# A change to a kernel

A Trainium2 kernel in raw Bass. Each change is traced through the code before it is run; then its result is given, and at the end why.

## The inputs

From the reference program:

~~~python
D_MODEL = 1024
BATCH = 1
SEQ = 1024
DEPTH = 1
CHUNK = 64
HEAD_DIM = 64
SB_HEADS = D_MODEL // 4 // HEAD_DIM
SB_WIDTH = SB_HEADS * HEAD_DIM
SB_BLOCK = 128
LRU_WIDTH = D_MODEL // 2
LRU_BLOCKS = 8
LRU_BLOCK_DIM = LRU_WIDTH // LRU_BLOCKS
LRU_C = 8.0
CONV_WIDTH = 4
SWA_HEADS = D_MODEL // 4 // HEAD_DIM
SWA_KV_HEADS = 2
SWA_GROUP = SWA_HEADS // SWA_KV_HEADS
SWA_WIDTH = SWA_HEADS * HEAD_DIM
SWA_KV_WIDTH = SWA_KV_HEADS * HEAD_DIM
WINDOW = 128
WINDOW_CHUNKS = WINDOW // CHUNK
REL_BUCKETS = 32
REL_MAX_DIST = 128
D_MIX = SB_WIDTH + LRU_WIDTH + SWA_WIDTH
D_IN = 3 * SB_WIDTH + 2 * LRU_WIDTH + SWA_WIDTH + 2 * SWA_KV_WIDTH
D_FF = 4 * D_MODEL
EPS = 1e-6
NEG_INF = -1e30
kernel_name = "hymba_style_sb_rglru_swa_encoder"
_drawn_inputs = setup_inputs
def setup_inputs(seed: int = 0) -> dict:
    key = jax.random.key(seed)
    ks = jax.random.split(key, 20)
    f32 = jnp.float32
    L = DEPTH
    def nrm(k, shape, scale):
        return jax.random.normal(k, shape, f32) * scale
    def gain(k, shape):
        return 1.0 + 0.05 * jax.random.normal(k, shape, f32)
    a0 = jax.random.uniform(ks[10], (L, LRU_WIDTH), f32, 0.9, 0.999)
    return {
        "x": jax.random.normal(ks[0], (BATCH, SEQ, D_MODEL), f32),
        "g_pre_mix": gain(ks[1], (L, D_MODEL)),
        "w_in": nrm(ks[2], (L, D_MODEL, D_IN), D_MODEL ** -0.5),
        "conv_w": nrm(ks[3], (L, CONV_WIDTH, LRU_WIDTH), CONV_WIDTH ** -0.5),
        "conv_b": nrm(ks[4], (L, LRU_WIDTH), 0.01),
        "lru_wa": nrm(ks[5], (L, LRU_BLOCKS, LRU_BLOCK_DIM, LRU_BLOCK_DIM), LRU_BLOCK_DIM ** -0.5),
        "lru_ba": nrm(ks[6], (L, LRU_WIDTH), 0.01),
        "lru_wx": nrm(ks[7], (L, LRU_BLOCKS, LRU_BLOCK_DIM, LRU_BLOCK_DIM), LRU_BLOCK_DIM ** -0.5),
        "lru_bx": nrm(ks[8], (L, LRU_WIDTH), 0.01),
        "lru_lambda": jnp.log(a0) - jnp.log1p(-a0),
        "swa_sinks": nrm(ks[9], (L, SWA_HEADS), 0.5),
        "rel_bias": nrm(ks[11], (REL_BUCKETS, SWA_HEADS), 0.5),
        "g_group": gain(ks[12], (L, D_MIX)),
        "w_out": nrm(ks[13], (L, D_MIX, D_MODEL), D_MIX ** -0.5),
        "g_post_mix": gain(ks[14], (L, D_MODEL)),
        "g_pre_mlp": gain(ks[15], (L, D_MODEL)),
        "w_ff_in": nrm(ks[16], (L, D_MODEL, D_FF), D_MODEL ** -0.5),
        "w_ff_out": nrm(ks[17], (L, D_FF, D_MODEL), D_FF ** -0.5),
        "g_post_mlp": gain(ks[18], (L, D_MODEL)),
    }
def setup_inputs(seed=0):
    import zlib
    import numpy as np
    out = dict(_drawn_inputs(seed))
    spreads = {}
    factors = {'lru_ba': 41.591, 'lru_bx': 29.392, 'swa_sinks': 200.0}
    for name, (base, spread) in spreads.items():
        noise = np.random.default_rng([zlib.crc32(name.encode()), seed]).standard_normal(out[name].shape)
        drawn = base * np.exp(spread * noise) if base else spread * noise
        out[name] = __import__('jax').numpy.asarray(drawn.astype(out[name].dtype))
    for name, factor in factors.items():
        out[name] = (out[name] * factor).astype(out[name].dtype)
    return out
~~~

## The kernel

This version passes the check below. Parts that the changes do not touch are left out, as marked.

~~~python
import math
from contextlib import ExitStack
import numpy as np
import concourse.bass as bass
from concourse import mybir
F32 = mybir.dt.float32
F32R = mybir.dt.float32r
U32 = mybir.dt.uint32
ALU = mybir.AluOpType
ACT = mybir.ActivationFunctionType
AX_X = mybir.AxisListType.X
P = 128
BANK = 512
S = 1024
# ... lines 15 to 27 left out
TOK = S // P
# ... lines 29 to 31 left out
IN_COLS = [768, 1024, 1280, 1536, 0, 256, 1792, 2048, 512]
N_IN = len(IN_COLS)
# ... lines 34 to 41 left out
A_SLOTS, B_SLOTS = 3, 4
# ... lines 43 to 54 left out
def encoder_layer(nc, x, w_in, lru_wa, lru_wx, swa_sinks, rel_bias, w_out, g_post_mix, w_ff_in,
# ... lines 56 to 58 left out
    with ExitStack() as ctx:
        K = 1024
        base = (nc.sbuf_base + 31) // 32 * 32
        ACT_AT, W_AT, STAGE_AT, Y_AT, X_AT, WORK_AT, CONST_AT = (
# ... lines 63 to 94 left out
        b_op = at("b_op", [P, B_SLOTS, 2, 2, BANK], W_AT + 8 * K, F32R)
        a_op = at("a_op", [P, A_SLOTS, 2, 2, BANK], ACT_AT, F32R)
# ... lines 97 to 148 left out
        ps = ctx.enter_context(nc.psum_tensor("ps", [P, 8, BANK], F32))
# ... lines 150 to 196 left out
        y_ready, y_added = sem("y_ready"), sem("y_added")
# ... lines 198 to 203 left out
        a_hi_ready, a_lo_ready, b_hi_ready, b_lo_ready = (
            sem("a_hi_ready"), sem("a_lo_ready"), sem("b_hi_ready"), sem("b_lo_ready"))
# ... lines 206 to 223 left out
                return xr[:, 8 + n, :]
            return y[:, 2 * min(g - 4, 2) + n, :]
        sq_t = [y[:, 0, :], y[:, 1, :]]
        sk_t = [y[:, 2, :], y[:, 3, :]]
        sv_t = [y[:, 4, :], y[:, 5, :]]
        cq_t = y[:, 6:8, :].rearrange("p i n -> p (i n)")
        ck_t, cv_t = xr[:, 8, :], xr[:, 9, :]
        o_t = [work[:, 0, :], work[:, 1, :], *[xr[:, 4 + c, :] for c in range(LRU_TILES)],
               work[:, 2, :], work[:, 3, :]]
        def w_slot(t, slot, kind):
            v = t[:, slot, :]
            return (v.rearrange("p (k n) -> p k n", k=KD) if kind == "in"
                    else v.rearrange("p (k n) -> p k n", k=OUT_K))
        MIX_SETS = ((0, 1), (2, 3), (4, 5), (6, 7))
        N_ROOTS = 1 + len(MIX_SETS)
        BY_TENSOR = {0: 0, 1: 2, 2: 4}
        FINAL = (3, 4, 5, 6, 7)
        GAINED = ((0, 0), (1, 0), (2, 0), (3, 0), (4, 1), (5, 1), (0, 1), (1, 1), (2, 1), (3, 1),
                  (6, 1), (7, 1), (4, 0), (5, 0), (6, 0), (7, 0))
        def gains_of(i):
            return 1 + max(GAINED.index((i, c)) for c in range(2))
        def gained_rows(i):
            return y_gained[(0, 1, 0, 2)[i // 2]][:, i % 2, :]
        def h_rows(i):
            return y[:, i, :] if i < 6 else gained_rows(i)
        DVE_TURNS = (5, 7, 9, 11)
        def turned_bank(t):
            return t if t < 4 else 4 + t % 4
        def turns_off(eng, t):
            by_dve = sum(u <= t for u in DVE_TURNS)
            eng.wait_ge(ut_by_act, t + 1 - by_dve)
            if by_dve:
                eng.wait_ge(ut_by_dve, by_dve)
        def turn_off(eng, t):
            by_dve = sum(u <= t for u in DVE_TURNS)
            if t in DVE_TURNS:
# ... lines 260 to 267 stand in the diff
        ROUNDED = (1, 2, 3, 0)
        Y0 = 6 * TOK
        CONV_AFTER = tuple(8 + 6 * c for c in range(LRU_TILES))
        GATES_AFTER = tuple(f + 2 for f in CONV_AFTER)
        INPUT_AFTER = tuple(f + 3 for f in CONV_AFTER)
        SCAN_AFTER = tuple(f + 4 for f in CONV_AFTER)
        def banks_out(n):
            return TOK * (n if n <= 2 else 2 * n - 2)
        def tile_copied(g, n):
            return 4 * g + 3 + n
        def slot_free(eng, g):
            if 2 <= g < N_IN + 2:
                eng.wait_ge(proj_ready, 4 * (g - 1))
            elif g >= N_IN + 2:
                eng.wait_ge(y_ready, banks_out(g - 1 - N_IN))
        UNITS = [(p, t) for p, ts in ((0, (7, 6, 5, 4, 0, 1, 2, 3)), (1, (4, 5, 6, 7, 3, 2, 1, 0)))
                 for t in ts]
        HEADS = 2 * len(UNITS)
        CHAIN = 4
        LEAD = 3
        def keys(n):
            return P * (UNITS[n // 2][1] + 1)
        def pieces(n):
            return -(-keys(n) // BANK)
        def win_piece(h, c=0):
            return 2 * h + c
        def piece(n, c=0):
            return 8 + sum(pieces(m) for m in range(n)) + c
        def piece_bank(i):
            return 4 + (i if i < 4 else i % 2)
        def turned_slot(i):
            return wt_slots[i % 3]
        WINDOW_ROWS = 2
        FILL_UNITS = (0, 1, 2, 3, 6, 7, 8, 9, 10, 11, 12, 13)
        N_EARLY = WINDOW_ROWS + len(FILL_UNITS)
        SUM_UNIT, SPREAD_UNIT = 4, 8
# ... lines 304 to 312 left out
        LAST_BANKS = 4 * ((N_PRODUCTS - 1) % 2)
# ... lines 314 to 353 left out
        def _(sp):
            def half_granule(dst, src, piece, slot):
                if not (isinstance(piece, int) and piece < 2):
                    sp.wait_ge(w_lo_ready, piece - 1)
                sp.dma_start(dst, src).then_inc(stage_loaded[slot], 16)
# ... lines 359 to 416 left out
            for m, w in enumerate((lru_wa, lru_wx)):
# ... lines 418 to 421 left out
            for g in range(3, N_IN):
                load_in(g, w_in[0], IN_COLS[g])
            for n in range(2):
                load_out(N_IN + n, w_out[0], (2 * P, 4 * P), 512 * n)
            load_out_by_group(N_IN + 2, w_out[0], 0)
            load_out_by_group(N_IN + 3, w_out[0], 512)
# ... lines 428 to 449 left out
            sp.wait_ge(y_ready, 2 * TOK)
            sp.dma_start(wq21[:, :, :], block_of(0, 1, 0)).then_inc(wq_loaded[2], 16)
            for i in range(TOK):
                if i == 4:
                    sp.dma_start(wq12[:, :, :], block_of(0, 0, 1)).then_inc(wq_loaded[1], 16)
                if i == 6:
                    sp.wait_ge(y_ready, Y0)
# ... lines 457 to 484 left out
        def _(pool):
# ... lines 486 to 511 left out
            def sum_squares(grp, tiles):
                pool.wait_ge(grp_sq, sum(len(x) for x in GROUPS[:grp + 1]))
# ... lines 514 to 538 left out
            pool.wait_ge(w_lo_ready, 2 * (N_IN + N_OUT))
# ... lines 540 to 546 left out
        def _(pe):
# ... lines 548 to 588 left out
            def token_major(slot, a_hi, a_lo, s, ks, bank, first=0, last=OUT_K - 1):
                whi, wlo = w_slot(w_hi, slot, "out"), w_slot(w_lo, slot, "out")
# ... lines 591 to 615 left out
            def group_sums(grp, bank, squares):
                pe.wait_ge(sq_summed, grp + 1)
# ... lines 618 to 622 left out
            def square_turns(grp, squares):
                pe.wait_ge(sq_summed, grp + 1)
                for i in range(TOK):
                    mm = nc.tensor.transpose(ps[:, SQUARE_BANKS[grp][i // 4], P * (i % 4):P * (i % 4 + 1)],
# ... lines 627 to 658 left out
            for g in range(1, N_IN):
                pe.wait_ge(w_lo_ready, 2 * (g + 1))
                for half in range(HALVES):
                    for n in range(2):
# ... lines 663 to 669 left out
                        if f == 4 * N_IN - 1:
# ... lines 671 to 685 left out
                        if f == 4 * N_IN - 4:
                            window_scores(0)
                        if f == 4 * N_IN - 3:
                            pe.wait_ge(proj_copied, 4 * N_IN - 3)
# ... lines 690 to 736 left out
            def scores(u):
                p, t = UNITS[u]
                if u == 0:
                    pe.wait_ge(proj_copied, 4 * N_IN)
# ... lines 741 to 777 left out
            def recurrent_out(n, ks=range(OUT_K)):
                g, s = divmod(n, TOK)
                if s == 0 and ks[0] == 0:
                    pe.wait_ge(w_lo_ready, 2 * (N_IN + g + 1))
# ... lines 782 to 792 left out
                mm = token_major((N_IN + g) % 2, f_hi, f_lo, s, ks, bank_out(n))
                if ks[-1] == OUT_K - 1:
                    mm.then_inc(y_ready, 1)
# ... lines 796 to 820 left out
                if u in FILL_UNITS:
                    recurrent_out(row_of(u), range(2, OUT_K))
                if u == SUM_UNIT:
                    square_turns(1, win_sq[:, 0, :])
            recurrent_out(N_EARLY, range(1))
            weighted(len(UNITS) - 1)
            recurrent_out(N_EARLY, range(1, OUT_K))
            for n in range(N_EARLY + 1, 2 * TOK):
                recurrent_out(n)
            def turn_hidden_inputs(ts):
                for t in ts:
                    half, k = divmod(t, KD)
                    pe.wait_ge(hn_ready, 4 * (half + 1))
                    if t < 4:
                        pe.wait_ge(grp_var, 3)
                    elif t < 8:
                        pe.wait_ge(y_added, added_to(Y0))
                    else:
                        turn_off(pe, t - 4)
                    for i in range(4):
                        mm = nc.tensor.transpose(ps[:, turned_bank(t), P * i:P * (i + 1)],
                                                 h_rows(4 * half + i)[:, P * k:P * (k + 1)],
                                                 ident[:, :])
                    mm.then_inc(xt_ready, 1)
            for e, (s, g) in enumerate(OUT_ORDER):
                n = 2 * TOK + 2 * e
                if e == 0:
                    pe.wait_ge(o_copied, 4)
                if s == 0:
                    pe.wait_ge(w_lo_ready, 2 * (N_IN + g + 1))
                for i, k in enumerate((2, 0)):
                    pe.wait_ge(mix_lo, 6 + 2 * i)
                    if n + i >= N_EARLY + 4:
                        pe.wait_ge(y_added, added_to(n + i - 3))
                    token_major((N_IN + g) % 2, act_hi, act_lo, s, (k, k + 1), bank_out(n + i),
# ... lines 856 to 866 stand in the diff
                                    (stat[:, 0, k, cols], stat[:, 1, k, cols]),
                                    (mov[:, 0, k, :], mov[:, 1, k, :]),
                                    fresh and kk == 0 and k == 0, kk == 1 and k == 1, True)
            TURNS_AT = ({4: (4,), 5: (5,), 6: (6,), 7: (7,)},
                        {2: (8,), 3: (9,), 4: (10,), 5: (11,), 6: (12,), 7: (13,)})
            def product(s, i):
                n = PRODUCTS * s + i
                last = n == N_PRODUCTS - 1
                for kk in range(2):
                    pe.wait_ge(a_lo_ready, 2 * n + kk + 1)
                    pe.wait_ge(b_lo_ready, 2 * n + kk + 1)
                    if kk == 0 and n >= 2:
                        if act_reads(n - 1):
                            pe.wait_ge(act_evicted, act_reads(n - 1))
                        if dve_reads(n - 1):
                            pe.wait_ge(dve_evicted, dve_reads(n - 1))
                    if last:
                        continue
                    for k in range(2):
                        for t in range(4):
                            if n == 0:
                                turn_hidden_inputs(TURNS_AT[kk].get(4 * k + t, ()))
                                if kk == 0 and k == 0:
                                    turn_off(pe, t)
                            elif n == 1 and kk == 0 and k == 0:
                                turn_off(pe, 2 * KD - 4 + t)
                            mm = half_product(s, n, kk, k, t, i in FRESH)
                            if kk == 1 and k == 1 and t % 2:
                                mm.then_inc(product_done, 1)
                    if kk == 0:
                        mm.then_inc(half_done, 1)
                if last:
                    for t in range(4):
                        for kk in range(2):
                            for k in range(2):
# ... lines 902 to 918 left out
        def _(act):
# ... lines 920 to 924 left out
            def round_weights(s, slot):
                nc.scalar.copy(w_hi[:, slot, 1024 * s:1024 * (s + 1)], stage[:, s, :])\
                    .then_inc(w_hi_ready, 1)
            def split_hi(g, slot):
                slot_free(act, g)
                for s in range(2):
                    if s and g >= N_IN + 2:
                        act.wait_ge(window_w_loaded, 32 * (g - N_IN - 1))
                    else:
                        act.wait_ge(stage_loaded[s], 16 * (g + 1))
                    round_weights(s, slot)
# ... lines 936 to 951 left out
            def spread_copy():
                act.wait_ge(rs_spread, 1)
                for half in range(2):
                    ins = nc.scalar.copy(rs_row[:, BANK * half:BANK * (half + 1)],
                                         ps[:, 5 + 2 * half, :])
                ins.then_inc(rs_row_ready, 1)
            def group_rsqrt(grp):
                cols = slice(TOK * grp, TOK * (grp + 1))
                act.wait_ge(grp_var, grp + 1)
                after(nc.scalar.activation(ln_var[:, cols], var[:, cols], ACT.Ln))
                nc.scalar.activation(rs0[:, cols], ln_var[:, cols], ACT.Exp, scale=-0.5)\
                    .then_inc(grp_rs0, 1)
# ... lines 964 to 970 left out
            def round_quarter(q):
                s, odd = divmod(q, 2)
                act.wait_ge(stage_loaded[s] if odd else quarter_loaded[s], 16)
                nc.scalar.copy(w_hi[:, 0, BANK * q:BANK * (q + 1)],
# ... lines 975 to 987 left out
            nc.scalar.copy(rel_row, ps[0:4, 4, 0:REL_SPAN + 1]).then_inc(rel_copied, 1)
# ... lines 989 to 1034 left out
            for g in range(N_IN):
                if g == 2:
                    act.wait_ge(band_ready, 1)
                    by_head = ps[:, 5, :].rearrange("p (v a k) -> p v a k", v=2, a=2)
                    for a in range(2):
                        rows = slice(HEAD * a, HEAD * (a + 1))
                        nc.scalar.copy(bias_band[rows, :].rearrange("p (v k) -> p v k", v=2),
# ... lines 1042 to 1045 left out
                if g == N_IN - 2:
# ... lines 1047 to 1049 left out
                if g == N_IN - 1:
# ... lines 1051 to 1058 left out
            def window_value_copies():
                act.wait_ge(cv_turned, 1)
                act.wait_ge(proj_ready, 4 * N_IN)
                for b in range(2):
                    nc.scalar.copy(cvtok[:, 4 * b:4 * b + 4, :], ps[:, 6 + b, :]).then_inc(cv_copied, 1)
# ... lines 1064 to 1074 left out
            def recurrent_row(n):
                g, s = divmod(n, TOK)
                act.wait_ge(y_ready, n + 1)
# ... lines 1078 to 1082 left out
            def window_copies(h):
                if h == 3:
                    act.wait_ge(win_out, 2)
                for c in range(2):
                    act.wait_ge(turned_ready, win_piece(h, c) + 1)
                    nc.scalar.copy(turned_slot(h)[:, BANK * c:BANK * (c + 1)],
                                   ps[:, piece_bank(win_piece(h, c)), :]).then_inc(turned_copied, 1)
            def window_output(part, half):
                n = 2 * part + half
                act.wait_ge(win_out, n + 1)
                nc.scalar.copy(work[:, 2:4, 2 * P * n:2 * P * (n + 1)]
# ... lines 1094 to 1113 left out
            def turned_copies(n):
# ... lines 1115 to 1118 left out
                for c in range(pieces(n)):
                    stop = min(BANK * (c + 1), keys(n))
                    act.wait_ge(turned_ready, piece(n, c) + 1)
                    nc.scalar.copy(turned_slot(n + 4)[:, BANK * c:stop],
# ... lines 1123 to 1127 left out
            def output_copy(chain):
                p, half = chain // 2, 1 - chain % 2
                act.wait_ge(pv_done, CHAIN * (chain + 1))
                nc.scalar.copy(o_t[p][:, BANK * half:BANK * (half + 1)], ps[:, 6, :])\
# ... lines 1132 to 1134 left out
            group_rsqrt(0)
# ... lines 1136 to 1151 left out
            for n in range(HEADS):
# ... lines 1153 to 1174 left out
                if n == SPLIT_HEADS[0]:
                    split_hi(N_IN + 1, (N_IN + 1) % 2)
                if n == SPLIT_HEADS[1]:
                    split_hi(N_IN + 2, N_IN % 2)
            nc.scalar.preload_act_table_set("natural_log_exp_and_others")
            output_copy(len(UNITS) // CHAIN - 1)
            group_rsqrt(1)
# ... lines 1182 to 1186 left out
            split_hi(N_IN + 3, (N_IN + 1) % 2)
            group_rsqrt(2)
# ... lines 1189 to 1201 left out
            def turned(ts):
                for t in ts:
                    half, k = divmod(t, KD)
                    act.wait_ge(xt_ready, t + 1)
                    nc.scalar.activation(ut[half][:, k, :], ps[:, turned_bank(t), :], ACT.Copy,
                                         scale=g_pre_mlp_c[:, k:k + 1]).then_inc(ut_by_act, 1)
# ... lines 1208 to 1212 left out
                    if i in (P1, P2, P4):
                        name, t = {P1: ("f11", f11), P2: ("f12", f12), P4: ("f22", f22)}[i]
                        act.wait_ge(f_ready, f_count(s, name))
                    else:
                        name, t = {P6: ("S2", f11), P5: ("S1", f21), P7: ("S3", a_sum),
                                   P3: ("S4", f12)}[i]
                        act.wait_ge(sums_ready, sum_count(s, name))
                    return t[:, ks, :]
                if i in (P1, P2, P4):
                    first = 4 * (i != P1) + 2 * kk
                    half = int(i == P4)
                    if s == 0:
                        turns_off(act, KD * half + first + 1)
                    return ut[half][:, first:first + 2, :]
                if i == P5:
                    act.wait_ge(sums_ready, 3)
                    return ut[1][:, ks, :]
                name, t = {P6: ("S2", a_sum), P7: ("S3", f21), P3: ("S4", a_sum)}[i]
                if s == 0 and i == P6 and kk == 0:
                    act.wait_ge(half_summed, 2)
                else:
                    act.wait_ge(sums_ready, sum_count(s, name))
                return t[:, ks, :]
            def b_source(s, i, kk):
                ks = slice(2 * kk, 2 * kk + 2)
                if i in (P1, P2, P3):
                    block, t = {P1: (0, wq11), P2: (2, wq21), P3: (3, wq22)}[i]
                    act.wait_ge(wq_loaded[block], 16 * (s + 1))
                else:
                    name, t = {P6: ("T2", wq11), P5: ("T1", w_sum), P7: ("T3", wq12),
                               P4: ("T4", wq21)}[i]
                    act.wait_ge(sums_ready, sum_count(s, name))
                return t[:, ks, :]
            def round_a(n, kk):
                half = 2 * n + kk
# ... lines 1248 to 1260 stand in the diff
                    round_b(n, kk)
            def evict(n):
                s, i = divmod(n, PRODUCTS)
                if i not in (P1, P6, P5, P4) or s % 2 and s > 1:
                    return
                if s == 1 and i == P1:
                    for t in range(6, TOK):
                        act.wait_ge(h_stored[t], 16)
                if s % 2 == 0 and i == P1 and s:
                    act.wait_ge(a_lo_ready, halves(s - 1, P4))
                    act.wait_ge(sums_ready, sum_count(s - 1, "T1"))
                if s % 2 == 0 and i == P4:
                    act.wait_ge(a_lo_ready, halves(s, P7))
                for pair in range(2):
                    act.wait_ge(product_done, 2 * n + pair + 1)
                    ts = slice(2 * pair, 2 * pair + 2)
                    if s % 2:
                        first = 2 * pair + (0 if i in (P1, P6) else 4)
                        c = 0 if i in (P1, P4) else 1
                        dst = y[:, first:first + 2, BANK * c:BANK * (c + 1)]
                    else:
                        dst = {P1: f11, P6: f12, P5: f22, P4: f21}[i][:, ts, :]
                    b = 4 * (n % 2) + 2 * pair
                    if s % 2 == 0 and i == P4:
                        nc.scalar.activation(dst, ps[:, b:b + 2, :], ACT.Relu)\
                            .then_inc(act_evicted, 1)
                    else:
                        nc.scalar.copy(dst, ps[:, b:b + 2, :]).then_inc(act_evicted, 1)
                if s % 2 == 0 and i == P4:
                    act.wait_ge(act_evicted, act_reads(n + 1))
                    nc.scalar.activation(f21[:, :, :], f21[:, :, :], ACT.Square)\
                        .then_inc(f_ready, 1)
            n_relu = [0]
            def relu_squared(s, i):
                f = {P2: f11, P7: f22, P3: f12}[i]
                act.wait_ge(dve_evicted, dve_reads(PRODUCTS * s + i + 1))
                n_relu[0] += 1
                nc.scalar.activation(f[:, :, :], f[:, :, :], ACT.Relu).then_inc(f_relu, 1)
                act.wait_ge(f_relu, n_relu[0])
                nc.scalar.activation(f[:, :, :], f[:, :, :], ACT.Square).then_inc(f_ready, 1)
            mix_squares(0)
            mix_squares(1)
            mix_root(0)
            mix_squares(2)
            scaled(0)
            scaled(1)
            mix_squares(3)
            mix_root(1)
            mix_squares(4)
            scaled(2)
# ... lines 1311 to 1329 stand in the diff
            turned((12, 13, 14, 15))
            round_operands(1, [1])
            SQUARES_AT = {1: (6,), 2: (7,), 3: (0,), 4: (1,), 5: (2,), 6: (3,), 7: (4,), 8: (5,)}
            def late_squares(i, c, total):
                n_squares[0] += 1
                act.wait_ge(sumsq_ready, n_squares[0] - 1)
                src = (y[:, i, BANK * c:BANK * (c + 1)] if total is sumsq_b or i < 4
                       else ps[:, LAST_BANKS + i - 4, :])
                nc.scalar.activation(junk_late[:, BANK * c:BANK * (c + 1)], src, ACT.Square,
                                     accum_out=total[:, i:i + 1]).then_inc(sumsq_ready, 1)
            def seed(i, bank):
                nc.scalar.copy(ps[:, bank:bank + 2, :].rearrange("p b n -> p (b n)"),
                               h_back[0][:, i, :]).then_inc(h_seeded, 1)
            last = PRODUCTS * (STAGES - 1)
            for n in range(N_PRODUCTS):
                s, i = divmod(n, PRODUCTS)
                if n:
                    evict(n - 1)
                    if n + 1 < N_PRODUCTS:
                        round_operands(n + 1)
                    for t in SQUARES_AT.get(n, ()):
                        scaled_squares(t)
                if s % 2 == 0 and i in (P6, P3, P4):
                    relu_squared(s, i - 1 if i != P6 else P2)
                if n == last + P7:
                    act.wait_ge(a_lo_ready, halves(STAGES - 1, P7))
                    act.wait_ge(dve_evicted, dve_reads(last + P2 + 1))
                    for i in range(4):
                        late_squares(i, 0, sumsq_b)
                if n == last + P3:
                    act.wait_ge(dve_evicted, dve_reads(last + P7 + 1))
                    for i in range(4, TOK):
                        late_squares(i, 1, sumsq_b)
            act.wait_ge(sumsq_ready, n_squares[0])
            def last_squares(i):
                act.wait_ge(product_done, 2 * (N_PRODUCTS - 1) + i - 3)
# ... lines 1366 to 1398 left out
            for i, bank in BY_TENSOR.items():
                act.wait_ge(sums_in_banks, i + 1)
                nc.scalar.copy(y[:, i, :], ps[:, bank:bank + 2, :].rearrange("p b n -> p (b n)"))\
                    .then_inc(out_by_act, 1)
        @block.vector
        def _(dve):
# ... lines 1405 to 1409 left out
            def rest_weights(g, s, slot):
                dve.wait_ge(w_hi_ready, 2 * g + s + 1)
                cols = slice(1024 * s, 1024 * (s + 1))
                nc.vector.tensor_tensor(w_lo[:, slot, cols], stage[:, s, :],
                                        w_hi[:, slot, cols].bitcast(F32), ALU.subtract)\
                    .then_inc(w_lo_ready, 1)
            def split_lo(g, slot):
                for s in range(2):
                    rest_weights(g, s, slot)
# ... lines 1419 to 1431 left out
            def group_variance(grp, bank):
                cols = slice(TOK * grp, TOK * (grp + 1))
                dve.wait_ge(grp_sum, grp + 1)
                nc.vector.tensor_scalar(var[:, cols], ps[:, bank, 0:TOK],
                                        1.0 / (P * len(GROUPS[grp])), EPS, ALU.mult, ALU.add)\
                    .then_inc(grp_var, 1)
            def turned_variance(grp):
                cols = slice(TOK * grp, TOK * (grp + 1))
                dve.wait_ge(grp_sum, grp + 1)
                for half, bank in enumerate(SQUARE_BANKS[grp]):
                    first = TOK * grp + 4 * half
                    ins = nc.vector.tensor_reduce(
                        var[:, first:first + 4],
                        ps[:, bank, :].rearrange("p (i k) -> p i k", k=P), AX_X, ALU.add)
                after(ins)
                nc.vector.tensor_scalar(var[:, cols], var[:, cols],
                                        1.0 / (P * len(GROUPS[grp])), EPS, ALU.mult, ALU.add)\
                    .then_inc(grp_var, 1)
            def group_rsqrt(grp):
                dve.wait_ge(grp_rs0, grp + 1)
                newton(slice(TOK * grp, TOK * (grp + 1))).then_inc(grp_rstd, 1)
                dve.wait_ge(grp_rstd, grp + 1)
# ... lines 1454 to 1477 left out
            split_lo(1, 1)
# ... lines 1479 to 1532 left out
            def copy_scaled(g, half, n):
                dve.wait_ge(proj_ready, 4 * g + 2 * half + n + 1)
                toks = slice(BANK * half, BANK * (half + 1))
                src = ps[:, proj_bank(g, n, half), :]
                scale = SCALE if g in (4, CQ) else 1.0
                if g != CQ:
                    ins = nc.vector.scalar_tensor_tensor(
                        out=proj_tile(g, n)[:, toks], in0=src, scalar=scale, in1=rs_row[:, toks],
                        op0=ALU.mult, op1=ALU.mult)
                else:
                    own = cq_t[HEAD * n:HEAD * (n + 1), S * half:S * (half + 1)]\
                        .rearrange("p (c a q) -> p a c q", a=2, q=CHUNK)
                    for a in range(2):
                        rows = slice(HEAD * a, HEAD * (a + 1))
                        ins = nc.vector.scalar_tensor_tensor(
                            out=own[:, a], in0=src[rows, :].rearrange("p (c q) -> p c q", q=CHUNK),
# ... lines 1549 to 1605 left out
            for g in range(N_IN):
                for half in range(HALVES):
                    for n in range(2):
# ... lines 1609 to 1618 left out
                        if f == 4 * N_IN - 4:
# ... lines 1620 to 1626 left out
                        if f == 4 * N_IN - 3:
# ... lines 1628 to 1632 left out
                        if f == 4 * N_IN - 2:
                            rest_recurrent(2)
                            rest_recurrent(3)
                if g < N_IN - 1:
                    split_lo(g + 2, g % 2)
# ... lines 1638 to 1645 left out
                                             backward(sb_mask, S - keys(n) + 1, keys(n) - 1),
                                             1.0, ALU.mult, ALU.max).then_inc(left_scanned, 1)
                dve.wait_ge(left_scanned, n + 1)
                dve.wait_ge(beta_masked, n + 1)
                nc.vector.tensor_tensor(w[:, 0:keys(n) - 1], w[:, 0:keys(n) - 1],
                                        left[:, 1:keys(n)], ALU.mult).then_inc(w_ready, 1)
            group_rsqrt(0)
            shift_v()
            window_norm(2)
            window_norm(3)
            value_copies(0)
            def recurrent_row(n):
                g, s = divmod(n, TOK)
                dve.wait_ge(y_ready, n + 1)
                dst = (y_early if s < 4 else y)[:, s, BANK * g:BANK * (g + 1)]
                nc.vector.tensor_scalar(dst, ps[:, bank_out(n), :], rstd[:, s:s + 1], None,
                                        ALU.mult).then_inc(y_added, 1)
            dve.wait_ge(tables_ready, 2)
            for n in range(HEADS):
                u, a = divmod(n, 2)
                stick(n)
                if n == 0:
                    value_copies(1)
                if n - CHAIN in MIX_HEADS:
                    k = MIX_HEADS.index(n - CHAIN)
                    rest_group(4 + k, 6 + k, act_hi, act_lo, 2 + k)
                if n == SPLIT_HEADS[0] + CHAIN:
                    split_lo(N_IN + 1, (N_IN + 1) % 2)
                if n == SPLIT_HEADS[1] + CHAIN:
                    split_lo(N_IN + 2, N_IN % 2)
                if n == 2 * SUM_UNIT + 5:
                    turned_variance(1)
            left = list(range(N_EARLY, 2 * TOK))
            for k in range(2):
                rest_group(6 + k, k, act_hi, act_lo, k)
# ... lines 1681 to 1687 stand in the diff
                    dve.wait_ge(xb_loaded[j // 2], 64)
                rsqrt(slice(tiles[0], tiles[-1] + 1), 2 + j)
                for i in tiles:
                    if i < TOK - 1:
                        dve.wait_ge(y_gain_done, i + 1)
                    else:
                        dve.wait_ge(last_gained, 1)
                    nc.vector.scalar_tensor_tensor(
                        out=y[:, i, :], in0=gained_rows(i), scalar=rstd[:, i:i + 1],
                        in1=x_again[:, i, :] if i < 4 else work[:, i - 4, :],
                        op0=ALU.mult, op1=ALU.add).then_inc(h_ready, 1)
            def gained_last():
                i = TOK - 1
                dve.wait_ge(y_added, mixed(i))
                nc.vector.tensor_tensor(gained_rows(i), y[:, i, :], rs_row[:, :], ALU.mult)\
                    .then_inc(last_gained, 1)
            def mix_rows(e, grps=(1, 2)):
                s, g = OUT_ORDER[e]
                cols = slice(BANK * (g % 2), BANK * (g % 2 + 1))
                for grp in grps:
                    n = 2 * TOK + 2 * e + grp - 1
                    dve.wait_ge(y_ready, n + 1)
                    if e == 0 and grp == 1:
# ... lines 1711 to 1719 stand in the diff
                        in1=(y_early if grp == 1 and s < 4 else y)[:, s, cols],
                        op0=ALU.mult, op1=ALU.add).then_inc(y_added, 1)
            def turned(ts):
                for t in ts:
                    half, k = divmod(t, KD)
                    dve.wait_ge(xt_ready, t + 1)
                    nc.vector.tensor_scalar(ut[half][:, k, :], ps[:, turned_bank(t), :],
                                            g_pre_mlp_c[:, k:k + 1], None, ALU.mult)\
                        .then_inc(ut_by_dve, 1)
            def a_source(s, i, kk):
                ks = slice(2 * kk, 2 * kk + 2)
                if s % 2:
                    return {P1: f11, P2: f12, P6: f11, P5: f21, P7: a_sum, P3: f12,
                            P4: f22}[i][:, ks, :]
                if i in (P1, P2, P4):
                    first = 4 * (i != P1) + 2 * kk
                    return ut[int(i == P4)][:, first:first + 2, :]
# ... lines 1737 to 1750 stand in the diff
                nc.vector.tensor_tensor(slot[:, 1], src, slot[:, 0].bitcast(F32),
                                        ALU.subtract).then_inc(b_lo_ready, 1)
            def rest_operands(n, kks=range(2)):
                if n == N_PRODUCTS:
                    return
                for kk in kks:
                    rest_a(n, kk)
                    rest_b(n, kk)
            def block_sum(s, name):
                u11, u12, u21, u22 = ut[0][:, 0:4], ut[0][:, 4:8], ut[1][:, 0:4], ut[1][:, 4:8]
                if name[0] == "T":
                    out, a, b = {"T1": (w_sum, wq12, wq11), "T2": (wq11, wq22, w_sum),
                                 "T3": (wq12, wq22, wq12), "T4": (wq21, wq21, wq11)}[name]
                    for block in {"T1": (0, 1), "T2": (3,), "T3": (), "T4": ()}[name]:
                        dve.wait_ge(wq_loaded[block], 16 * (s + 1))
                    if name != "T1":
                        dve.wait_ge(sums_ready, sum_count(s, "T2" if name == "T4" else "T1"))
                elif s % 2:
                    out, a, b = {"S1": (f21, f21, f22), "S2": (f11, f21, f11),
                                 "S3": (a_sum, f22, f11), "S4": (f12, f12, f11)}[name]
                    if name == "S1":
                        dve.wait_ge(f_ready, f_count(s, "f21"))
                    else:
                        dve.wait_ge(sums_ready, sum_count(s, "S1" if name == "S2" else "S2"))
                else:
                    out, a, b = {"S1": (u21, u21, u22), "S2": (a_sum, u21, u11),
                                 "S3": (f21, u22, a_sum), "S4": (a_sum, u12, a_sum)}[name]
                    if name == "S1":
                        turns_off(dve, 2 * KD - 1)
                    else:
                        dve.wait_ge(sums_ready, 3 if name == "S2" else sum_count(s, "S2"))
                nc.vector.tensor_tensor(out[:, :, :], a[:, :, :], b[:, :, :],
                                        ALU.add if name == "S1" else ALU.subtract)\
                    .then_inc(sums_ready, 1)
            def first_sum(name, kk):
# ... lines 1786 to 1814 left out
                           P3: (0, 1), P4: (1, 0)}[i]
                if s == 1:
                    if i in (P1, P6, P5, P4):
                        return
                    copied = {P2: P1, P7: P5, P3: P6}[i]
                    dve.wait_ge(act_evicted, act_reads(PRODUCTS * s + copied + 1))
                elif s == 3 and i == P4:
                    dve.wait_ge(act_evicted, act_reads(PRODUCTS * (s - 1)))
                dve.wait_ge(dve_evicted, n_evicted[0])
                for pair in range(2):
                    dve.wait_ge(product_done, 2 * n + pair + 1)
                    first = 4 * half + 2 * pair
                    added(y[:, first:first + 2, BANK * c:BANK * (c + 1)],
                          4 * (n % 2) + 2 * pair)
                    if s == STAGES - 1 and i == P7:
                        n_evicted[0] += 1
                        banks = ps[:, LAST_BANKS + 2 * pair:LAST_BANKS + 2 * pair + 2, :]
                        nc.vector.tensor_tensor(banks, banks, y[:, first:first + 2, 0:BANK],
                                                ALU.add).then_inc(dve_evicted, 1)
            def evict(n):
                s, i = divmod(n, PRODUCTS)
                if s % 2:
                    evict_output(n, s, i)
                else:
                    evict_hidden(n, s, i)
            n_gained = [0]
            def gained_half(i, c):
                assert GAINED[n_gained[0]] == (i, c)
                n_gained[0] += 1
                cols = slice(BANK * c, BANK * (c + 1))
                src = y[:, i, cols]
                if i >= 4 and c == 0:
                    dve.wait_ge(product_done, 2 * (N_PRODUCTS - 1) + i - 3)
                    dve.wait_ge(sumsq_ready, 4 * TOK + i + 1)
                    src = ps[:, LAST_BANKS + i - 4, :]
                nc.vector.tensor_tensor(out_gained[i // 2][:, i % 2, cols], src, rs_row[:, cols],
# ... lines 1851 to 1870 stand in the diff
            rest_operands(1, [0])
            block_sum(0, "T2")
            rest_operands(1, [1])
            first_sum("S1", 0)
            first_sum("S2", 0)
            first_sum("S1", 1)
            for n in range(N_PRODUCTS):
                s, i = divmod(n, PRODUCTS)
                if s % 2 and i == P1:
                    block_sum(s, "T2")
                    block_sum(s, "S1")
                if n == PRODUCTS * (STAGES - 1) + P3:
                    evict(n - 1)
                    rest_operands(n + 1, [0])
                    dve.wait_ge(b_lo_ready, halves(s, P3))
                    dve.wait_ge(dve_evicted, n_evicted[0])
                    gained_half(4, 1)
                    gained_half(5, 1)
                    rest_operands(n + 1, [1])
                elif n == P2:
                    rest_operands(n + 1, [0])
                    first_sum("S2", 1)
                    rest_operands(n + 1, [1])
                elif n:
                    if i != P2:
                        rest_operands(n + 1, [0])
                    evict(n - 1)
                    rest_operands(n + 1, range(2) if i == P2 else [1])
                for name in (SUMS_AT if s < STAGES - 1 else LAST_SUMS_AT)[i]:
                    if name == "T1":
                        if s + 1 < STAGES:
                            block_sum(s + 1, name)
                    elif n == 0:
                        pass
                    elif name != "S1" and (s and s % 2 == 0 or name != "T2"):
# ... lines 1906 to 1997 left out
~~~

## The check

Each version is built for the chip and then run in the instruction-level simulator with its race detector on. The run must end, and the outputs must be finite and agree with the reference within bounds. A version can fail by a data race, a semaphore race, a deadlock, NaN or inf, wrong values, a read of memory that it has not written, or a refusal by the build. The simulator fills memory that was never written with NaN and refuses most reads of bytes that still belong to an earlier tile.

## Change 1, to the kernel above

~~~diff
--- before.py
+++ after.py
@@ -260,8 +260,12 @@
                 eng.wait_ge(ut_by_dve, by_dve)
             else:
                 eng.wait_ge(ut_by_act, t + 1 - by_dve)
-        OUT_ORDER = ((0, 2), (1, 2), (0, 3), (1, 3)) + tuple((s, g) for s in range(2, TOK)
-                                                             for g in (2, 3))
+        OUT_ORDER = ((0, 2), (1, 2), (2, 2), (0, 3), (1, 3), (2, 3)) + tuple(
+            (s, g) for s in range(3, TOK) for g in (2, 3))
+        def a_slot(half):
+            return a_op[:, (2 - half) % A_SLOTS]
+        def b_slot(half):
+            return b_op[:, (half + 3) % B_SLOTS]
         def mixed(i):
             return added_to(2 * TOK + 2 * (OUT_ORDER.index((i, 3)) + 1))
         GROUPS = ((2, 3, 4, 5), (6, 7), (0, 1))
@@ -856,11 +860,11 @@
                                 first=k, last=k + 1).then_inc(y_ready, 1)
                 if e == 0:
                     square_turns(2, work[:, 4, :])
-                if e == len(OUT_ORDER) - 2:
+                if e == len(OUT_ORDER) - 4:
                     turn_hidden_inputs((0, 1, 2, 3))
             def half_product(s, n, kk, k, t, fresh):
                 half = 2 * n + kk
-                a, b = a_op[:, (half + 2) % A_SLOTS], b_op[:, (half + 3) % B_SLOTS]
+                a, b = a_slot(half), b_slot(half)
                 cols = slice(P * t, P * (t + 1))
                 stat, mov = (a, b) if s % 2 else (b, a)
                 return three_passes(ps[:, 4 * (n % 2) + t, :],
@@ -1248,13 +1252,13 @@
                 src = a_source(*divmod(n, PRODUCTS), kk)
                 if half >= A_SLOTS:
                     half_read(act, half - A_SLOTS)
-                nc.scalar.copy(a_op[:, (half + 2) % A_SLOTS, 0], src).then_inc(a_hi_ready, 1)
+                nc.scalar.copy(a_slot(half)[:, 0], src).then_inc(a_hi_ready, 1)
             def round_b(n, kk):
                 half = 2 * n + kk
                 src = b_source(*divmod(n, PRODUCTS), kk)
                 if half >= B_SLOTS:
                     half_read(act, half - B_SLOTS)
-                nc.scalar.copy(b_op[:, (half + 3) % B_SLOTS, 0], src).then_inc(b_hi_ready, 1)
+                nc.scalar.copy(b_slot(half)[:, 0], src).then_inc(b_hi_ready, 1)
             def round_operands(n, kks=range(2)):
                 for kk in kks:
                     round_a(n, kk)
@@ -1311,19 +1315,22 @@
             scaled(3)
             mix_squares(5)
             mix_root(2)
+            turned((0, 1))
+            round_a(0, 0)
+            turned((2, 3))
             act.wait_ge(h_ready, 6)
             round_b(0, 0)
             mix_squares(6)
-            turned((0, 1))
-            round_a(0, 0)
-            turned((2, 3))
+            act.wait_ge(y_ready, Y0 - 2)
+            round_b(0, 1)
+            act.wait_ge(y_ready, Y0 - 1)
+            round_a(0, 1)
             mix_squares(7)
             mix_root(3)
             scaled(4)
             scaled(5)
-            round_operands(0, [1])
+            turned((4,))
             scaled(6)
-            turned((4,))
             scaled(7)
             turned((6, 8, 10))
             round_operands(1, [0])
@@ -1681,7 +1688,8 @@
             group_rsqrt(1)
             for n in left:
                 recurrent_row(n)
-            split_lo(N_IN + 3, (N_IN + 3) % 2)
+            rest_weights(N_IN + 3, 0, (N_IN + 3) % 2)
+            turned_variance(2)
             def mix_tiles(j):
                 tiles = MIX_SETS[j]
                 if j in (0, 2):
@@ -1711,9 +1719,6 @@
                         dve.wait_ge(row_copied, N_EARLY)
                     if grp == 2 or s >= 4:
                         dve.wait_ge(y_added, added_to(n))
-                    if e == 0 and grp == 2:
-                        turned_variance(2)
-                        group_rsqrt(2)
                     nc.vector.scalar_tensor_tensor(
                         out=y[:, s, cols], in0=ps[:, bank_out(n), :],
                         scalar=rstd[:, TOK * grp + s:TOK * grp + s + 1],
@@ -1737,14 +1742,14 @@
                 return {P6: a_sum, P5: ut[1], P7: f21, P3: a_sum}[i][:, ks, :]
             def rest_a(n, kk):
                 half = 2 * n + kk
-                slot = a_op[:, (half + 2) % A_SLOTS]
+                slot = a_slot(half)
                 dve.wait_ge(a_hi_ready, half + 1)
                 nc.vector.tensor_tensor(slot[:, 1], a_source(*divmod(n, PRODUCTS), kk),
                                         slot[:, 0].bitcast(F32), ALU.subtract)\
                     .then_inc(a_lo_ready, 1)
             def rest_b(n, kk):
                 half = 2 * n + kk
-                slot = b_op[:, (half + 3) % B_SLOTS]
+                slot = b_slot(half)
                 src = {P1: wq11, P2: wq21, P6: wq11, P5: w_sum, P7: wq12, P3: wq22,
                        P4: wq21}[n % PRODUCTS][:, 2 * kk:2 * kk + 2, :]
                 dve.wait_ge(b_hi_ready, half + 1)
@@ -1851,20 +1856,24 @@
                                         ALU.mult).then_inc(out_gain_done, 1)
             SUMS_AT = (("T2", "S1", "S2"), ("T3",), ("S3",), ("S4",), ("T4",), (), ("T1",))
             LAST_SUMS_AT = (("T2", "S1", "S2"), ("T3",), ("S3", "T4"), ("S4",), (), (), ())
-            mix_rows(0)
-            for j in range(3):
-                for e in range(4 * j + 1, 4 * j + 5):
+            mix_rows(0, (1,))
+            group_rsqrt(2)
+            mix_rows(0, (2,))
+            rest_weights(N_IN + 3, 1, (N_IN + 3) % 2)
+            for j, es in enumerate((range(1, 6), range(6, 9), range(9, 13))):
+                for e in es:
                     mix_rows(e)
                 mix_tiles(j)
             mix_rows(13)
             rest_b(0, 0)
+            rest_a(0, 0)
             mix_rows(14)
             mix_rows(15, (1,))
-            rest_a(0, 0)
+            rest_b(0, 1)
             mix_rows(15, (2,))
             gained_last()
+            rest_a(0, 1)
             mix_tiles(3)
-            rest_operands(0, [1])
             turned((5, 7))
             block_sum(0, "T1")
             turned((9, 11))
~~~

### Trace

1. Hunks, in order.
 - `OUT_ORDER`: (2,2) moves to index 2, and (0,3), (1,3), (2,3) stand at 3, 4, 5. `a_slot` becomes (2-half)%3. `b_slot` keeps (half+3)%4.
 - PE: `turn_hidden_inputs((0,1,2,3))` moves from e=14 to e=12 (banks 0 to 3, `xt_ready`). `half_product` uses the helpers.
 - ACT: `round_a`/`round_b` use the helpers. The turned copies and `round_a(0, 0)` come before the `h_ready` 6 wait. `round_b(0, 1)` follows `y_ready` Y0-2, and `round_a(0, 1)` follows Y0-1. `turned((4,))` precedes `scaled(6)`.
 - DVE: the two halves of the last weights are separated; `turned_variance(2)` comes between them and `group_rsqrt(2)` between the two parts of row e=0. `rest_a`/`rest_b` use the helpers. The loop over e is regrouped, and the rests of halves 0 and 1 move among rows 13 to 15.

2. Order table. Indices: 0 (0,2), 1 (1,2), 2 (2,2), 3 (0,3), 4 (1,3), 5 (2,3), 6 (3,2), 7 (3,3), up to 14 (7,2), 15 (7,3). That makes 6+10=16 entries, each (s,g) once. `if s == 0` waits `w_lo_ready` 24 at e=0 and 26 at e=3, the first use of each weight block. `mixed(i)` looks up index (i,3): 3, 4, 5, 7, 9, 11, 13, 15, still the later half of each row and still increasing. It closes.

3. DVE grouping: are a tile set's rows finished before `mix_tiles(j)`? j=0 needs e≤4 and has done 5. j=1 needs 7 and has done 8. j=2 needs 11 and has done 12. j=3 has everything. ACT calls `mix_squares(2)` before `scaled(0)`, and row 2 completes at e=5, inside the first group. Row 3 completes at e=7, before `mix_tiles(1)`. No cycle there.

4. Does the weight split starve anyone? `rest_weights(12,0,0)` raises `w_lo_ready` to 25. Then `turned_variance(2)` waits `grp_sum` 3, which comes from PE's `square_turns(2, ...)` at e=0. PE's e=0 needs `o_copied` 4, `w_lo_ready` 24 and `mix_lo` 6 and 8; n=16, 17 are below `N_EARLY + 4`=18, so no `y_added` wait is printed. `square_turns` needs `sq_summed` 3 from Pool. Pool also has `pool.wait_ge(w_lo_ready, 2 * (N_IN + N_OUT))`, that is 26 with N_OUT 4. The `sum_squares` of group 2 behind that wait would be a cycle. The calls are left out. The wait stands near Pool's end with only seven left-out lines after it, about the length of the loop that makes `y_gained`, so the printed lines do not show a cycle.

5. Group 2 root: ACT's `group_rsqrt(2)` waits `grp_var` 3, and DVE's waits `grp_rs0` 3 before newton. `mix_rows(0, (1,))` needs only group 1's rstd, made by `group_rsqrt(1)`; group 2's is ready before `mix_rows(0, (2,))`. The second weights half follows at once, before DVE's e=1 and with PE needing it only at e=3. PE at n=18 and 19 (e=1) waits for adds before n=15 and 16; e=2 needs adds before 17 and 18, both of e=0. All are reachable.

6. PE turns at e=12. They read `h_rows(0..3)` behind `hn_ready` 4 and write banks 0 to 3 behind `grp_var` 3. ACT's `scaled(3)` stands before `mix_squares(5)`, which needs e=11. PE's e=12 (n=40, 41) needs adds before n=37 and 38, all from e≤10, or e=11 when counted loosely. DVE's e=12 needs only `y_ready` 42, signalled before the turns. Nothing in `mix_tiles(2)` waits on the turns: `mix_root(2)` precedes `turned((0, 1))` on ACT. It closes.

7. Correction to step 6: `added_to(n)` is the count before row n (`mix_rows` waits for it before its own increment), so n=40 needs row n=36 (e=10) and n=41 needs n=37. This is weaker still.

8. B operands. b_op starts at W_AT+8K with 8 KiB slots. With w_hi and w_lo as two 8 KiB slots each and stage after them, half 0 takes slot 3 (stage) and half 1 takes slot 0 (w_hi slot 1). That holds g=2, since (9+2)%2=1. May half 1 be written at `y_ready` 46? The last g=2 row is e=14, n=44 and 45, so the count reaches 46 when n=45 is done. The Trainium skill states that matmuls complete in program order and that an increment attached to a matmul fires on completion. The remaining e=15 reads slot 0 of the weights. Half 2 goes to slot 1 (w_lo slot 0) only after `turned((6, 8, 10))`, hence after e=15. It closes if that layout, whose lines are left out, holds.

9. A operands. Half 0 is slot 2 as before. Half 1 moves from slot 0 to 1, and half 2 from 1 to 0. PE runs `(2, 0)`: n=46 reads k=2,3 and n=47 reads k=0,1. The wait `Y0 - 1`=47 frees k=2,3. With 4 KiB per k of act_hi at ACT_AT, slot 1 is bytes 8K to 16K, exactly k=2,3; slot 0 (k=0,1) is written after e=15. The old code wrote slot 2 while e=15 could be running, so slot 2 lies off the live act tiles. Is reuse intact? Half 3 gives (2-3)%3=2, the slot of half 0, and `half_read(act, half - A_SLOTS)` names half 0. The period is 3, and every writer and reader uses the helper.

10. Early ACT writes. `turned((0, 1))` writes ut[0] before the `h_ready` 6 wait that used to precede it. Could ut[0] share bytes with work rows 0 and 1, read by `mix_tiles(2)`? The addresses are left out. The f tiles are dead after `y_ready` 16 and could hold it, so no printed line shows an overlap. `round_b(0, 0)`, which overwrites stage, keeps its `h_ready` 6.

11. Wait chain at the end. DVE after `mix_rows(13)`: `rest_b(0, 0)` needs `b_hi_ready` 1, given after xt 4 and `h_ready` 6, both reached. `rest_a(0, 0)` has `a_hi_ready` 1. ACT `mix_squares(6)` needs e=13, done. `y_ready` 46 needs adds through n=41. `y_ready` 47 (n=46) needs n=42. Both are issued before DVE's stalls. `rest_b(0, 1)` comes after row 15's first part, `rest_a(0, 1)` after the last, each with ACT's matching round free to run. `round_a(0, 1)` checks `ut_by_act` 4, met by `turned((2, 3))`. The increments on `a_hi_ready`, `b_hi_ready`, `a_lo_ready` and `b_lo_ready` stay in half order.

12. `turned((4,))` before `scaled(6)`: PE's t=4 comes in product 0, kk=0, needing `a_lo_ready` 1, `b_lo_ready` 1, `hn_ready` 4 and `added_to(Y0)`. None needs `scaled(6)`. t=8 needs `hn_ready` 8 and `turn_off(pe, 4)`, both later on ACT without a cycle. ACT's turn order stays 0, 1, 2, 3, 4, 6, 8, 10, so its counts hold.

13. Weighing. No fault follows from the printed lines. The riskiest new access is `round_a(0, 1)` into slot 1 while e=15's second product may run; `act.wait_ge(y_ready, Y0 - 1)` with the k order (2, 0) closes it. What is left is unseen: ut[0]'s address and the place of Pool's `sum_squares` of group 2. The forecast is a pass.

Verdict before the run: it passes the check (chance of passing: 78 in 100).

### Result

The version passed the check. It also gave the right result on a Trainium2 chip.

## Why change 1 passed

A near version failed with a data race:

~~~text
RaceCondition: Single-core race (core 0)
WRITE(b_op_73) without proper synchronization with prior op READ(w_lo_81) which is PE instruction #1792, but this WRITE is only synchronized with PE instructions through #1784.
Prior Instruction I-2590 :  PE Matmult out=[dt.float32@ps_set+2048:[[4096, 128], [1, 512]]] in=[dt.float32r@w_lo_81_set:[[4096, 128], [1, 512]], dt.float32r@act_hi_49_set+896:[[8192, 128], [1, 128]]] start_tensor_calc=False stop_tensor_calc=False tile_size=(128, 128) tile_position=(0, 0) 
[cut]
~~~

From that version to this one:

~~~diff
--- before.py
+++ after.py
@@ -266,5 +266,5 @@
             return a_op[:, (2 - half) % A_SLOTS]
         def b_slot(half):
-            return b_op[:, (3, 1, 0, 2)[half % B_SLOTS]]
+            return b_op[:, (half + 3) % B_SLOTS]
         def mixed(i):
             return added_to(2 * TOK + 2 * (OUT_ORDER.index((i, 3)) + 1))
~~~

The riskiest spot is the new early `round_b(0, 1)`, issued behind `act.wait_ge(y_ready, Y0 - 2)`. That wait proves n=45 done, but the two products of e=15 (n=46, 47) may still be running. They read weight slot `(N_IN + g) % 2` = 12 % 2 = 0. `b_op` starts at `W_AT + 8 * K` with 8 KiB slots, so with `w_hi` and `w_lo` adjacent (their addresses are left out, but the message agrees) slot 0 is `w_hi` slot 1 and slot 1 is `w_lo` slot 0. `return b_op[:, (half + 3) % B_SLOTS]` sends half 1 to slot 0, whose last reader is e=14, n=45.

The near version's `(3, 1, 0, 2)` sent half 1 to slot 1. Its message names a write of `b_op_73` against a PE read of `w_lo_81` at offset 0, with `act_hi` at 896 = 7 × 128, so token tile 7, k=0. That is a matmul of the last product, n=47. The wait reached PE only through #1784, and the read is #1792. The writer is likely the ACT copy of `round_b(0, 1)`, since the message does not name its engine.

The code's addresses and counts decide the case. The Trainium skill supplies that matmuls complete in program order and that an increment on a matmul fires on its completion.

The trace in hindsight. The forecast was right. Step 8 decided it: half 1 lies in `w_hi` slot 1, last read at n=45, while e=15 reads weight slot 0. Step 9 does the same for the A operand. Step 8's layout rested on left-out addresses, and the near message supports it. Step 4 inferred the place of Pool's `sum_squares` of group 2 from line counts, and step 10 guessed at the address of `ut[0]`. The pass settles both for the simulator: no deadlock and no reported overlap. The chip run shows only a right result.

To carry over. When an operand copy into a ring laid over retiring weights is moved ahead of the last reader, map each half to its slot in bytes and check that the count waited on covers the last matmul reading those bytes. A different permutation of the same slots can break the same wait.
